# A change to a kernel

A Trainium2 kernel in raw Bass. Each change is traced through the code before it is run; then its result is given, and at the end why.

## The inputs

From the reference program:

~~~python
D_MODEL = 1024
BATCH = 1
SEQ = 1024
DEPTH = 2
DEC_BATCH = 8
DEC_SEQ = 4
PAST_LEN = 2048
PAGE_SIZE = 128
D_MIX = D_MODEL
H_A = 4
W_A = (3 * D_MIX) // 8
DV_A = W_A // H_A
DK_A = DV_A // 2
CHUNK_A = 128
POOL_WINDOWS = (2, 4, 8, 16)
G_B = 4
W_B = D_MIX // 4
CG_B = W_B // G_B
POOL_HIST = 15
DH_C = 64
W_C = D_MIX - W_A - W_B
H_C = W_C // DH_C
Q_BLOCK = 128
D_FF = 4 * D_MODEL
EPS = 1e-6
FGATE_BIAS_C = 3.0
IN_SIZES = (H_A * DK_A, H_A * DK_A, W_A, H_A, H_A, W_A, W_B, W_C, W_C, W_C, H_C)
N_IN = H_A * DK_A * 2 + W_A * 2 + H_A * 2 + W_B + W_C * 3 + H_C
kernel_name = "hymba_mlstm_pool_fox_decode_step"
_drawn_inputs = setup_inputs
def setup_inputs(seed: int = 0) -> dict:
    key = jax.random.key(seed)
    ks = jax.random.split(key, 26)
    f32 = jnp.float32
    def nrm(k, shape, s):
        return jax.random.normal(k, shape, f32) * s
    n_pages = PAST_LEN // PAGE_SIZE
    n_phys = (5 * DEC_BATCH * n_pages + 3) // 4
    page_table = jax.random.permutation(ks[0], n_phys)[:DEC_BATCH * n_pages].reshape(DEC_BATCH, n_pages).astype(jnp.int32)
    off_fa = col_offset(4)
    off_fc = col_offset(10)
    gate_off = jnp.zeros((N_IN,), f32)
    gate_off = gate_off.at[off_fa:off_fa + H_A].set(jnp.linspace(3.0, 6.0, H_A))
    gate_off = gate_off.at[off_fc:off_fc + H_C].set(FGATE_BIAS_C)
    return {
        "x_prompt": nrm(ks[1], (BATCH, SEQ, D_MODEL), 1.0),
        "x_sample": nrm(ks[2], (DEC_BATCH, DEC_SEQ, D_MODEL), 1.0),
        "c_prompt": nrm(ks[3], (BATCH, D_MODEL), 1.0),
        "c_sample": nrm(ks[4], (DEC_BATCH, D_MODEL), 1.0),
        "cache_k": nrm(ks[5], (DEPTH, n_phys, PAGE_SIZE, H_C, DH_C), 1.0),
        "cache_v": nrm(ks[6], (DEPTH, n_phys, PAGE_SIZE, H_C, DH_C), 1.0),
        "cache_logf": jax.nn.log_sigmoid(nrm(ks[7], (DEPTH, n_phys, PAGE_SIZE, H_C), 1.0) + FGATE_BIAS_C),
        "page_table": page_table,
        "state_C": nrm(ks[8], (DEPTH, DEC_BATCH, H_A, DV_A, DK_A), 0.1),
        "state_n": nrm(ks[9], (DEPTH, DEC_BATCH, H_A, DK_A), 0.1),
        "state_m": nrm(ks[10], (DEPTH, DEC_BATCH, H_A), 0.5),
        "state_pool": nrm(ks[11], (DEPTH, DEC_BATCH, POOL_HIST, W_B), 1.0),
        "w_ada": nrm(ks[12], (DEPTH, D_MODEL, 6 * D_MODEL), 0.5 * D_MODEL ** -0.5),
        "b_ada": nrm(ks[13], (DEPTH, 6 * D_MODEL), 0.02),
        "g_norm1": 1.0 + nrm(ks[14], (DEPTH, D_MODEL), 0.05),
        "g_norm2": 1.0 + nrm(ks[15], (DEPTH, D_MODEL), 0.05),
        "w_in": nrm(ks[16], (DEPTH, D_MODEL, N_IN), D_MODEL ** -0.5),
        "b_in": nrm(ks[17], (DEPTH, N_IN), 0.02) + gate_off[None, :],
        "g_head_a": 1.0 + nrm(ks[18], (DEPTH, H_A, DV_A), 0.05),
        "w_pool": nrm(ks[19], (DEPTH, G_B, CG_B, CG_B), CG_B ** -0.5),
        "s_pool": 1.0 + nrm(ks[20], (DEPTH, W_B), 0.1),
        "w_out": nrm(ks[21], (DEPTH, D_MIX, D_MODEL), D_MIX ** -0.5),
        "w_up": nrm(ks[22], (DEPTH, D_MODEL, D_FF), D_MODEL ** -0.5),
        "w_down": nrm(ks[23], (DEPTH, D_FF, D_MODEL), D_FF ** -0.5),
        "g_final": 1.0 + nrm(ks[24], (D_MODEL,), 0.05),
    }
def setup_inputs(seed=0):
    import zlib
    import numpy as np
    out = dict(_drawn_inputs(seed))
    spreads = {}
    factors = {'cache_logf': 4.945, 'g_head_a': 8.0, 's_pool': 3.16}
    for name, (base, spread) in spreads.items():
        noise = np.random.default_rng([zlib.crc32(name.encode()), seed]).standard_normal(out[name].shape)
        drawn = base * np.exp(spread * noise) if base else spread * noise
        out[name] = __import__('jax').numpy.asarray(drawn.astype(out[name].dtype))
    for name, factor in factors.items():
        out[name] = (out[name] * factor).astype(out[name].dtype)
    return out
~~~

## The kernel

This version passes the check below. Parts that the changes do not touch are left out, as marked.

~~~python
import numpy as np
import concourse.bass as bass
from concourse import mybir
from concourse.alu_op_type import AluOpType as ALU
F32, F32R, I32, BF16 = mybir.dt.float32, mybir.dt.float32r, mybir.dt.int32, mybir.dt.bfloat16
ACT = mybir.ActivationFunctionType
AXX = mybir.AxisListType.X
P = 128
LAYERS, DM, DFF = 2, 1024, 4096
SEQ, NB, NT = 1024, 8, 4
NS = NB * NT
TOK = SEQ + NS
NCH, CW = 3, TOK // 3
KT = DM // P
CH = SEQ // P
# ... lines 16 to 21 left out
FF_GROUPS = DFF // DM
EPS = 1e-6
BIG = 1e30
QA, KA, VA, GT, OA, U, QC, KC, VC, NF = 0, 2, 4, 7, 8, 11, 13, 16, 19, 22
# ... lines 26 to 38 left out
def trunk(nc, xT, cT, consts, suffix, params, g_final, w_first, first_params, w_ada, next_params, w_in, w_out, w_ff, state, hist, kv, lfT, pages,
# ... lines 40 to 51 left out
    ROW = TOK * 4
# ... lines 53 to 65 left out
    aH = tile("aH", [P, KT, TOK], aH0, F32R)
    aL = tile("aL", [P, KT, TOK], aL0, F32R)
    F = tile("F", [P, NF, TOK], F0)
    x = tile("x", [P, KT, TOK], F0)
    hH = tile("hH", [P, KT, TOK], F0 + 2 * KT * ROW, F32R)
    hL = tile("hL", [P, KT, TOK], F0 + KT * ROW, F32R)
# ... lines 72 to 86 left out
    def sem(name):
        if name not in named:
            named[name] = nc.alloc_semaphore(name)
            sems.append(named[name])
        return named[name]
    def c(name, rows=P):
        return con[0:rows, CONST[name]]
# ... lines 94 to 103 left out
    def chain_on(eng, done, base=0):
# ... lines 105 to 140 left out
    a_done, a_taken, a_folded, a_moved, a_padded = (sem(f"start_ada_{n}") for n in ("done", "taken", "folded", "moved", "padded"))
# ... lines 142 to 176 left out
    def modulate(act, N, sc, sh, tiles=range(KT)):
# ... lines 178 to 185 left out
        nc.vector.tensor_tensor(aL[:, k, 0:SEQ], plain[k % 4][:], aH[:, k, 0:SEQ].bitcast(F32), ALU.subtract).then_inc(N["low"], 1)
# ... lines 187 to 208 left out
    def stream(name, source, spot=lambda n: n % 2, home=lambda n: (whi[n % 2], wlo[n % 2]), freed=lambda n: NCH * (n - 1) if n >= 2 else 0, landed_before=0):
# ... lines 210 to 223 left out
        def split_low(dve, n):
            wh, wl = home(n)
            dve.wait_ge(s["high"], n + 1)
            nc.vector.tensor_tensor(wl[:], raw[spot(n)][:], wh[:].bitcast(F32), ALU.subtract).then_inc(s["split"], 1)
        return s, load, split_high, split_low
    def part_product(p, part, k, high, low, home=None):
        wh, wl = home or (whi[p], wlo[p])
        for w, a in ((wh, high), (wh, low), (wl, high)):
            last = nc.tensor.matmul(PS[:, 3 * p + part, 0:CW], w[:, k, :], a[:, k, part * CW:(part + 1) * CW],
                                    start=k == 0 and w is wh and a is high, stop=k == KT - 1 and w is wl)
        return last
    def panel(pe, s, n, high, low, beside=None, after=None):
        pe.wait_ge(s["split"], n + 1)
        for part in range(NCH):
# ... lines 238 to 246 left out
    def panel_by_tile(pe, s, n, high, low, tile_ready, beside=None, after=None):
# ... lines 248 to 256 left out
        last.then_inc(s["done"], NCH)
        if after:
            after(n)
    def panel_pair(pe, s, N, high, low):
        for k in range(KT):
            pe.wait_ge(N["low"], k + 1)
            if k == 0:
                for p in range(2):
                    pe.wait_ge(s["split"], p + 1)
# ... lines 266 to 268 left out
            for p in range(2):
                for part in range(NCH - 1 if k == 0 else 0, NCH):
                    last = part_product(p, part, k, high, low)
                if k == KT - 1:
                    last.then_inc(s["done"], NCH)
    def emptied_panel(act, s, n, func):
        act.wait_ge(s["done"], NCH * (n + 1))
        if n >= 2:
            act.wait_ge(s["used"], n - 1)
        nc.scalar.activation(three(ev[n % 2][:]), banks(n % 2), func).then_inc(s["room"], NCH)
    def add_residual(dve, link, s, n, gate, j):
        t = ev[n % 2]
        dve.wait_ge(s["room"], NCH * (n + 1))
# ... lines 282 to 291 left out
    i_par = sem("in_parameters")
# ... lines 293 to 297 left out
    with nc.Block() as block:
# ... lines 299 to 418 left out
        def _(dve):
# ... lines 420 to 462 left out
            dve.wait_ge(i_w["split"], 1)
# ... lines 464 to 467 left out
        S = {}
# ... lines 469 to 481 left out
    def phase_norm(S, N, first, dest, sc, sh):
# ... lines 483 to 505 left out
        def root(act, ph):
            act.wait_ge(N["summed"], first + ph + 1)
            nc.scalar.activation(S[f"roots{ph}"][:], PS[:, 6, 0:WIDE[ph] // 4], ACT.Sqrt, bias=c("eps")).then_inc(N["rooted"], 1)
# ... lines 509 to 523 left out
        def low(dve, ph, k):
            dve.wait_ge(N["high"], KT * (first + ph) + k + 1)
            r = prompt(ph)
            nc.vector.scalar_tensor_tensor(dl[:, k, r], buffer(ph, k)[:, 0:tokens(ph)], mod[:, sh + k, 0:1], dh[:, k, r].bitcast(F32),
                                           ALU.add, ALU.subtract).then_inc(N["low"], 1)
        def samples(dve, link):
# ... lines 530 to 537 left out
            nc.vector.tensor_tensor(dl[:, :, SEQ:TOK], few_[:], dh[:, :, SEQ:TOK].bitcast(F32), ALU.subtract).then_inc(N["few"], 1)
# ... lines 539 to 548 left out
    ORDER = PANEL_ROWS
    NPAN = len(ORDER)
# ... lines 551 to 588 left out
    def projection(l):
        begun = l > 0
        s, load, split_high, split_low = stream("in", lambda n: w_in[l * NPAN + n:l * NPAN + n + 1], spot=lambda n: n % 2 if n < 6 else 0,
                                                freed=lambda n: 5 if n == 2 else NCH * (n - 1) if n >= 2 else 0, landed_before=2 if begun else 0)
        N = norm("norm1", ROOTS + HALVES)
        sums, spread, root_part, invert_part, _, high_part, _, finish_norm = phase_norm(SB, N, -1, (aH, aL), SC1, SH1)
        biased, spilled, gated, zeroed, par_loaded = (sem(f"in_{n}") for n in ("biased", "spilled", "gated", "zeroed", "parameters"))
        logs_done, rows_done, exped, turned_rows, cols_done = (sem(f"rows_{n}") for n in ("logs", "ready", "exp", "turned", "columns"))
        row_store, pool_load, pool_store, late_load, late_store = (sem(f"in_{n}") for n in ("rows_out", "history", "pool_out", "state", "late_out"))
        averaged, pooled, mixed_pool, tails = (sem(f"pool_{n}") for n in ("averaged", "product", "moved", "tails"))
        names = ("query", "scores", "maxima", "clipped", "exp", "masked", "weighted", "out", "decay", "scaled", "values", "valued",
                 "keys", "update", "state", "moved", "squares", "rooted", "normal", "heads", "joined")
# ... lines 601 to 606 stand in the diff
        Z = F[:, GT, :]
        ada_loaded = [sem(f"ada_loaded{i}") for i in range(3)]
        ada_rows, ada_taken, ada_folded, ada_moved, ada_clean = (sem(f"ada_{n}") for n in ("rows", "taken", "folded", "moved", "clean"))
        CONDS = 48
# ... lines 611 to 613 left out
        else:
            first_cond, groups = G1, [(at_, range(3 * i, 3 * i + 3)) for i, at_ in enumerate((1, 4, 6, 9, 11, 14, 16, 19))]
            loads_at = {2: (0,), 5: (1,), 6: (2, 3), 7: (4, 5), 8: (6,), 9: (7,)}
        rows_after = {at_: g for g, (at_, _) in enumerate(groups)}
        fold_after = {at_ + 2: g for g, (at_, _) in enumerate(groups)}
        condition = lambda i: w_ada[bass.ds(l * CONDS + i, 1)].rearrange("a p k n -> (a p) k n") if begun else \
# ... lines 620 to 623 left out
        with nc.Block() as block:
            @block.sync
            def _(sp):
                if begun:
                    sp.dma_start(par[:], params[bass.ds(l, 1)].rearrange("a p n -> (a p) n")).then_inc(par_loaded, 16)
                sp.dma_start(x_spill, x[:]).then_inc(spilled, 16)
                with nc.allow_non_contiguous_dma(reason="rows of 15"):
                    for j in range(2):
                        sp.dma_start(ext[:, j, :, 0:HIST], hist[bass.ds(l, 1), :, j].rearrange("a p b n -> (a p) b n")).then_inc(pool_load, 16)
# ... lines 633 to 636 left out
                for n in range(2, NPAN):
# ... lines 638 to 643 left out
                    if n == 8:
                        sp.wait_ge(rows_done, 2)
                        sp.dma_start(o_lf[bass.ds(l, 1)].rearrange("a p n -> (a p) n"), LC[0:HC, :]).then_inc(row_store, 16)
                        sp.dma_start(o_m[bass.ds(l, 1)].rearrange("a p n -> (a p) n"), mtrow[0:HA, SEQ - 1:SEQ]).then_inc(row_store, 16)
                        with nc.allow_non_contiguous_dma(reason="32 values"):
                            sp.dma_start(o_ms[bass.ds(l, 1)].rearrange("a p n -> (a p) n"), sam(mtrow)[:, :, NT - 1]).then_inc(row_store, 16)
                        sp.wait_ge(tails, 1)
                        sp.dma_start(o_pool[bass.ds(l, 1)].rearrange("a p b n -> (a p) b n"), tail[:]).then_inc(pool_store, 16)
                        for j in range(2):
                            sp.dma_start(o_pools[bass.ds(l, 1), :, j].rearrange("a p b n -> (a p) b n"), ext[:, j, :, NT:NT + HIST]).then_inc(pool_store, 16)
                sp.wait_ge(S["query"], CH + 1)
                sp.wait_ge(S["scaled"], CH + 1)
                sp.dma_start(C0[:], state[bass.ds(l, 1)].rearrange("a p b n -> (a p) b n")).then_inc(late_load, 16)
                sp.wait_ge(S["state"], CH)
                for e in range(2):
                    sp.dma_start(o_C[bass.ds(l, 1), 64 * e:64 * e + 64].rearrange("a p b n -> (a p) b n"),
                                 CT[64 * e:64 * e + 64].rearrange("p (b e) n -> p b e n", e=2)[:, :, e]).then_inc(late_store, 16)
                sp.wait_ge(s["room"], NCH * 18)
                sp.dma_start(o_k[bass.ds(l, 1)].rearrange("a p b n -> (a p) b n"), F[:, KC:KC + 3, :]).then_inc(late_store, 16)
                sp.wait_ge(S["state"], CH + 1)
                sp.dma_start(o_Cs[bass.ds(l, 1)].rearrange("a p b n -> (a p) b n"), C0[:]).then_inc(late_store, 16)
# ... lines 665 to 674 stand in the diff
            @block.gpsimd
            def _(pool):
                def mask(u):
# ... lines 678 to 682 left out
                if begun:
                    pool.sem_inc(s["high"], 2)
# ... lines 685 to 692 left out
                pool.wait_ge(s["room"], NCH)
                nc.gpsimd.tensor_copy(F[32:32 + HA, GT, :], F[96:96 + HA, QA, :]).then_inc(gated, 1)
                pool.wait_ge(gated, 1)
                nc.gpsimd.tensor_copy(F[0:HA, GT, :], F[32:32 + HA, QA, :]).then_inc(gated, 1)
                pool.wait_ge(gated, 2)
                pool.wait_ge(s["room"], 2 * NCH)
                nc.gpsimd.tensor_copy(F[64:64 + HC, GT, :], F[32:32 + HC, QA + 1, :]).then_inc(gated, 1)
# ... lines 700 to 711 left out
                pool.wait_ge(pool_store, 48)
                pool.wait_ge(s["split"], 6)
# ... lines 714 to 731 left out
            def _(pe):
                def third(n, part):
                    if part == 0:
                        pe.wait_ge(s["split"], n + 1)
                    pe.wait_ge(s["room"], (NCH * (n - 1) if n > 2 else 0) + part + 1)
                    for k in range(KT):
                        for w, a in ((whi[n % 2], aH), (whi[n % 2], aL), (wlo[n % 2], aH)):
                            last = nc.tensor.matmul(PS[:, part, 0:CW], w[:, k, :], a[:, k, part * CW:(part + 1) * CW],
                                                    start=k == 0 and w is whi[n % 2] and a is aH, stop=k == KT - 1 and w is wlo[n % 2])
                    last.then_inc(s["done"], 1)
                def turn_rows():
# ... lines 743 to 745 left out
                    pe.wait_ge(s["room"], 2 * NCH)
# ... lines 747 to 760 left out
                def begin(u):
                    ch, n = UNITS[u]
                    t0 = ch * P
                    if u == 0:
                        pe.wait_ge(s["room"], NCH * START)
# ... lines 766 to 842 left out
                def turn_values(t):
                    n = min(P, TOK - t * P)
                    if t == 0:
                        pe.wait_ge(s["room"], NCH * NPAN)
# ... lines 847 to 850 left out
                    for j in range(3):
                        last = nc.tensor.transpose(PS[0:n, (3 + t) % 8, j * P:(j + 1) * P], F[:, VC + j, t * P:t * P + n], ident)
                    last.then_inc(cacheable, 1)
                def condition_rows(g):
                    if g:
                        pe.wait_ge(ada_taken, g)
                    for at_, i in enumerate(groups[g][1]):
                        pe.wait_ge(ada_loaded[i % 3], 16 * (i // 3 + 1))
                        for k in range(KT):
                            q = k % 4
                            last = nc.tensor.matmul(PS[32 * q:32 * q + 9, 6, P * at_:P * at_ + P], cs[:, k, :], wad[i % 3][:, k, :],
                                                    start=k < 4, stop=k >= 4, skip_group_check=True)
                        last.then_inc(ada_rows, 1)
                def fold_rows(g):
                    pe.wait_ge(ada_taken, g + 1)
                    for at_, i in enumerate(groups[g][1]):
                        nc.tensor.matmul(PS[:, 7, 16 * i:16 * i + 9], mid_rows[:, P * at_:P * at_ + P], c("fold"), start=True, stop=True)\
                            .then_inc(ada_folded, 1)
                def conditions(at_):
                    if at_ in fold_after:
                        fold_rows(fold_after[at_])
                    if at_ in rows_after:
                        condition_rows(rows_after[at_])
# ... lines 874 to 888 stand in the diff
                    panel_pair(pe, s, N, aH, aL)
                nc.tensor.matmul(PS[:, 6, 0:3 * P], ident, con[:, CONST["head"]][:, 0:3 * P], start=True, stop=True).then_inc(ada_clean, 1)
                pe.wait_ge(ada_clean, 1)
                for n in range(2, NPAN):
                    u = n - START
                    third(n, 0)
                    conditions(3 * (n - 2))
                    if n == 6:
# ... lines 897 to 905 stand in the diff
                    if u == CH + 2:
                        finish(CH)
                    third(n, 2)
# ... lines 909 to 916 left out
            def _(act):
                def emptied(n, part):
                    r = ORDER[n]
                    act.wait_ge(s["done"], NCH * n + part + 1)
                    nc.scalar.activation(F[:, r, part * CW:(part + 1) * CW], PS[:, part, 0:CW], ACT.Sigmoid if OA <= r < OA + 3 else ACT.Identity,
                                         scale=con[:, CONST["scale"].start + r:CONST["scale"].start + r + 1],
                                         bias=par[:, PARAM["b_in"].start + r:PARAM["b_in"].start + r + 1]).then_inc(s["room"], 1)
                def emptied_first(n):
                    r = ORDER[n]
                    act.wait_ge(s["done"], 5 + n)
                    nc.scalar.activation(three(F[:, r, :]), banks(n), ACT.Identity, scale=con[:, CONST["scale"].start + r:CONST["scale"].start + r + 1],
                                         bias=par[:, PARAM["b_in"].start + r:PARAM["b_in"].start + r + 1]).then_inc(s["room"], NCH)
                def pool_moved(j):
                    act.wait_ge(pooled, j + 1)
                    nc.scalar.activation(three(F[:, U + j, :]), PS[:, 3:6, 0:CW], ACT.Identity, scale=par[:, PARAM["pool"]][:, j:j + 1]).then_inc(mixed_pool, 1)
# ... lines 932 to 941 left out
                def root_heads(u):
                    ch, n = UNITS[u]
                    act.wait_ge(S["squares"], u + 1)
                    nc.scalar.activation(small[0:n, 3, :], small[0:n, 2, :], ACT.Sqrt, scale=1.0 / DV, bias=c("eps")[0:n]).then_inc(S["rooted"], 1)
# ... lines 946 to 951 left out
                def decay(u):
# ... lines 953 to 955 left out
                    nc.scalar.activation(v_, v_, ACT.Exp, scale=-1.0).then_inc(S["exp"], 1)
# ... lines 957 to 987 left out
                for n in range(2, NPAN):
# ... lines 989 to 993 left out
                    if n == 14:
                        act.wait_ge(row_store, 48)
# ... lines 996 to 1012 left out
                    if n == 6:
                        act.wait_ge(turned_rows, 1)
                        act.wait_ge(s["split"], 6)
# ... lines 1016 to 1021 left out
                    if n == 4:
                        act.wait_ge(rows_done, 2)
                        nc.scalar.activation(R3[64:64 + HA, :], mtrow[0:HA, :], ACT.Exp, scale=-1.0).then_inc(exped, 1)
                        act.wait_ge(rows_done, 3)
                        nc.scalar.activation(R3[32:32 + HA, :], R3[32:32 + HA, :], ACT.Exp).then_inc(exped, 1)
                        nc.scalar.activation(arow[0:HA, :], arow[0:HA, :], ACT.Exp).then_inc(exped, 1)
# ... lines 1028 to 1036 left out
            def _(dve):
# ... lines 1038 to 1052 left out
                def maxima():
# ... lines 1054 to 1071 left out
                    nc.vector.tensor_tensor(w[:, SEQ:TOK].rearrange("p (b t) -> p b t", b=NB), sam(R3), end(sam(Mrow), NB, NT),
                                            ALU.subtract).then_inc(rows_done, 1)
# ... lines 1074 to 1076 left out
                    nc.vector.tensor_tensor(sam(arow), per_token(m0), sam(Mrow), ALU.subtract).then_inc(rows_done, 1)
                def two_parts(row, parts):
# ... lines 1079 to 1083 left out
                    dve.sem_inc(rows_done, 1)
# ... lines 1085 to 1089 left out
                def averages(j):
                    if j == 0:
                        dve.wait_ge(s["room"], 4 * NCH)
# ... lines 1093 to 1095 left out
                        nc.vector.tensor_copy(tail[:], F[:, U:U + 2, SEQ - HIST:SEQ]).then_inc(tails, 1)
# ... lines 1097 to 1119 left out
                    dve.sem_inc(averaged, 1)
# ... lines 1121 to 1225 left out
                if begun:
                    dve.sem_inc(s["split"], 2)
# ... lines 1228 to 1249 left out
                for n in range(START, NPAN):
# ... lines 1251 to 1274 left out
                    if u == CH + 1:
                        dve.wait_ge(S["joined"], CH)
                        for j in range(3):
                            link(nc.vector.tensor_tensor(F[:, OA + j, 0:SEQ], F[:, OA + j, 0:SEQ], F[:, VA + j, 0:SEQ], ALU.mult))
# ... lines 1279 to 1283 left out
                dve.wait_ge(S["joined"], CH + 1)
                link(nc.vector.tensor_tensor(F[:, OA:OA + 3, SEQ:TOK], F[:, OA:OA + 3, SEQ:TOK], F[:, VA:VA + 3, SEQ:TOK], ALU.mult))
                for t in range(1, TT, 2):
                    m = min(P, TOK - t * P)
# ... lines 1288 to 1293 stand in the diff
    VC0 = F0 + VC * ROW
    Fb = tile("Fb", [P, 2, SEQ], VC0)
    Trow = [[tile(f"Trow{s}{e}", [P, SEQ], W0 + 4096 * (2 * s + e)) for e in range(2)] for s in range(2)]
    PT = [tile(f"PT{i}", [P, 4, P], a) for i, a in enumerate([W0 + 16384 + 2048 * i for i in range(4)] + [VC0 + 8192, VC0 + 10240])]
# ... lines 1298 to 1312 left out
    low = tile("low", [P, 2 * NB], G0 + 1152)
# ... lines 1314 to 1321 left out
    share = tile("share", [NB, P], T1 + 12160)
# ... lines 1323 to 1336 left out
    def page_in(sp, l, n, page):
        step = n // GP
        sp.dma_start(KVp[n % (GP * RING)][:], kv[bass.ds(l, 1), bass.ds(page, 1)].rearrange("a c p n -> (a c p) n")).then_inc(sem(f"fox_kv{step % RING}"), 16)
# ... lines 1340 to 1373 left out
            for a in range(chunks(u)):
                piece[u, e, a] = len(piece)
    piece_user = [u for u, e, a in piece]
    def attention(l):
# ... lines 1378 to 1385 stand in the diff
        def is_full(eng, key):
            eng.wait_ge(S["filled"], index[key] + 1)
        def is_empty(eng, key):
            i = index[key]
            eng.wait_ge(S[slots[i][1]], emptied[i])
# ... lines 1391 to 1393 left out
        with nc.Block() as block:
            @block.sync
            def _(sp):
                def sums_of(b):
                    rows = past_sums[bass.ds(l, 1), :, b].rearrange("a r (o n) -> (a r) o n", o=1).to_broadcast([32, NT, PAST // 4])
# ... lines 1399 to 1421 left out
            def _(pool):
# ... lines 1423 to 1433 left out
                for j in range(3):
                    pool.wait_ge(S["cumulated"], j + 1)
                    nc.gpsimd.tensor_tensor(cum[:, :, j + 1], cum[:, :, j], cum[:, :, j + 1], ALU.add).then_inc(S["cumulated"], 1)
                    for e in range(2):
                        r = hp(e)
                        h = 2 * j + e
                        nc.gpsimd.tensor_copy(Qb[r, :, j, h * NT:(h + 1) * NT], F[r, QC + j, SEQ:TOK].rearrange("p (b t) -> p b t", b=NB))\
# ... lines 1441 to 1448 left out
                for i in range(NU):
# ... lines 1450 to 1454 left out
                        pool.wait_ge(S["past_exp"], b + 1)
                        nc.gpsimd.tensor_copy(PN[:, b, NT * b:NT * b + NT], LFb[b % 3][:, QW - NT:QW]).then_inc(S["pad"], 1)
                    if part == 1 and b + 1 < NB:
# ... lines 1458 to 1463 stand in the diff
                    nc.gpsimd.tensor_copy(whi[n][:], raw[n][:]).then_inc(out_high, 1)
            @block.tensor
            def _(pe):
# ... lines 1467 to 1474 left out
                def query_key(i):
# ... lines 1476 to 1479 left out
                    for half in range(qb // 4 + 1):
                        m = min(512, n - 512 * half)
                        for e in range(2):
                            nc.tensor.matmul(PS[:, 2 * e + half, 0:m], F[hp(e), QC + j, qb * P:(qb + 1) * P],
                                             F[hp(e), KC + j, 512 * half:512 * half + m], start=True, stop=half < qb // 4)
# ... lines 1485 to 1577 left out
                def turn_weights():
# ... lines 1579 to 1581 left out
                    nc.tensor.transpose(PS[:, bank[key], 0:NB], share[:], ident[0:NB, 0:NB]).then_inc(S["filled"], 1)
# ... lines 1583 to 1618 left out
            def turned_copy(eng, copy, name, u):
                for e in range(2):
                    for a in range(chunks(u)):
                        key = ("turned", u, e, a)
# ... lines 1623 to 1628 stand in the diff
                            copy(PT[at_ % 6][:, 0:m, :], PS[:, bank[key], 0:m * P].rearrange("p (k n) -> p k n", k=m)).then_inc(S[name], 1)
            @block.vector
            def _(dve):
                link = chain_on(dve, S["chain"])
                def forget(j):
                    for half in range(2):
# ... lines 1635 to 1641 stand in the diff
                def lows(i):
                    j, qb = units[i]
                    n = (qb + 1) * P
# ... lines 1645 to 1674 left out
                def new_turned(b, at_):
                    if b >= 2:
                        is_full(dve, ("past mixed", b - 2))
                    return nc.vector.tensor_copy(PTn[b % 2][:], PS[0:NS, at_, 2 * P:3 * P]).then_inc(S["new_out"], 1)
                def take_inverse(u, at_):
                    return nc.vector.tensor_copy(norms[u % 2][:], PS[:, at_, P:2 * P])
                def mixed(u):
# ... lines 1682 to 1689 left out
                    nc.vector.tensor_tensor(F[:, QC + j, qb * P:(qb + 1) * P], PS[:, bank[key], 0:P], norms[u % 2][:], ALU.mult).then_inc(S["dve"], 1)
# ... lines 1691 to 1700 left out
                def gather_stats():
# ... lines 1702 to 1706 left out
                    nc.vector.tensor_tensor(four(share[:]), wide_top, four(both[:, 0, :]), ALU.subtract).then_inc(S["gap"], 1)
                    dve.wait_ge(S["share"], 1)
# ... lines 1709 to 1711 left out
                    nc.vector.tensor_tensor(four(share[:]), four(share[:]), wide_top, ALU.mult).then_inc(S["weights"], 1)
                def pick_weights():
# ... lines 1714 to 1719 left out
                    dve.sem_inc(S["dve"], 1)
# ... lines 1721 to 1727 left out
                for i in range(NU + 2):
# ... lines 1729 to 1742 left out
                        take_inverse(0, bank["new turned", 0]).then_inc(S["dve"], 1)
                    if i >= 2:
                        mixed(i - 2)
# ... lines 1746 to 1751 stand in the diff
                        gather_stats()
                    if i == LAST + 1:
                        pick_weights()
                    if i == LAST + 2:
                        is_full(dve, ("mixed", max(u for at_, u in enumerate(piece_user) if at_ % 6 < 2)))
                        dve.wait_ge(out_high, 1)
                        nc.vector.tensor_tensor(wlo[0][:], raw[0][:], whi[0][:].bitcast(F32), ALU.subtract).then_inc(out_split, 1)
                        picked_out()
            @block.scalar
            def _(act):
                copy = lambda out, in_: nc.scalar.activation(out, in_, ACT.Copy)
                def forget(j):
                    for half in range(2):
# ... lines 1765 to 1771 stand in the diff
                def exps(i, e):
                    n = (units[i][1] + 1) * P
                    act.wait_ge(S["low"], 2 * i + e + 1)
                    nc.scalar.activation(Trow[i % 2][e][:, 0:n], Trow[i % 2][e][:, 0:n], ACT.Exp, scale=-1.0,
                                         bias=lowest[:, i % 4, e:e + 1], accum_out=sums[:, i % 4, e:e + 1]).then_inc(S["exp"], 1)
                def past_exp(b):
                    act.wait_ge(S["min"], b + 1)
                    act.wait_ge(S["fill"], b + 1)
                    nc.scalar.activation(LFb[b % 3][:], LFb[b % 3][:], ACT.Exp, scale=-1.0, bias=low[:, b:b + 1],
                                         accum_out=low[:, NB + b:NB + b + 1]).then_inc(S["past_exp"], 1)
                def past_turned(b):
                    key = ("past turned", b)
                    is_full(act, key)
# ... lines 1785 to 1790 stand in the diff
                            forget(i // CH)
                        exps(i, 0)
                    b, part = divmod(i, 3)
# ... lines 1794 to 1803 left out
                    if i == LAST:
                        act.wait_ge(S["gap"], 1)
                        nc.scalar.activation(share[:], share[:], ACT.Exp).then_inc(S["share"], 1)
    def out_and_mlp(l):
        up = lambda g, j: KT + 2 * KT * g + j
        down = lambda g, j: KT + 2 * KT * g + KT + j
        NP = KT + 2 * KT * FF_GROUPS
# ... lines 1811 to 1834 left out
        s, load, split_high, split_low = stream("ff", lambda n: w_out[l * KT + n:l * KT + n + 1] if n < KT else
# ... lines 1836 to 1838 left out
        N = norm("norm2", SUMS + ROOTS + HALVES)
        reload, high, late_high, mixed, chain, residual, stored = (sem(f"out_{n}") for n in
# ... lines 1841 to 1845 left out
        ada_single = sem("ada_loaded_single")
        ada_rows, ada_taken, ada_folded, ada_moved, ada_clean, nxt_loaded = (sem(f"ada_{n}") for n in ("rows", "taken", "folded", "moved", "clean", "next"))
# ... lines 1848 to 1853 left out
        with nc.Block() as block:
            @block.sync
            def _(sp):
# ... lines 1857 to 1859 left out
                for n in range(2, AHEAD):
# ... lines 1861 to 1868 left out
                    if n == KT:
                        sp.wait_ge(s["split"], KT)
# ... lines 1871 to 1881 left out
            def _(pool):
                def mix_high(part, k):
                    nc.gpsimd.tensor_copy(hH[:, k, cut(part)], F[:, MIX[k], cut(part)]).then_inc(late_high, 1)
# ... lines 1885 to 1893 left out
            def _(pe):
# ... lines 1895 to 1908 left out
                def third(n, part, operands, tile_ready=None, half=None):
                    for k in range(KT):
                        if tile_ready:
                            tile_ready(k)
                        last = part_product(n % 2, part, k, *operands, home(n))
                        if half and k == 4:
                            half()
                    last.then_inc(s["done"], 1)
                def by_phases(run, operands, ready):
                    n0 = START_OF[run]
                    sums, spread = (mid, end)[run][0:2]
                    if run:
                        pe.wait_ge(s["split"], n0 + 1)
                        pe.wait_ge(s["room"], NCH * (n0 - 1))
# ... lines 1923 to 1926 left out
                        last.then_inc(s["done"], 2)
# ... lines 1928 to 1930 left out
                    for j, part in wide:
                        pe.wait_ge(s["split"], n0 + j + 1)
                        if j >= 2:
                            pe.wait_ge(s["room"], NCH * n0 + 2 * (j - 1))
                        elif run:
                            pe.wait_ge(s["room"], NCH * (n0 - 1 + j))
                        third(n0 + j, part, operands, (lambda k: ready(part, k)) if j == 0 else None)
                    for j in range(KT):
                        if j == 0:
                            ready(NCH - 1, KT - 1)
                        if j >= 2:
                            pe.wait_ge(s["room"], NCH * n0 + 2 * KT + j - 1)
                        third(n0 + j, NCH - 1, operands)
                        if j == 0:
                            pe.wait_ge(N["added"], (KT - 2) * (2 * run + 1))
                            pe.wait_ge(N["squared"], KT * (2 * run + 1))
                            pe.wait_ge(s["room"], NCH * n0 + 2 * KT)
# ... lines 1948 to 1954 left out
                by_phases(0, (hH, hL), lambda part, k: pe.wait_ge(mixed, KT * part + k + 1))
                for part in range(NCH):
                    if part == NCH - 1:
                        pe.wait_ge(N["few"], 1)
                    for n in (up(0, 0), up(0, 1)):
                        pe.wait_ge(s["split"], n + 1)
                        pe.wait_ge(s["room"], NCH * KT)
                        if part == 0 and n == up(0, 1):
                            pe.wait_ge(N["low"], KT)
                        third(n, part, (hH, hL), (lambda k: pe.wait_ge(N["low"], (KT if part == NCH - 1 else 0) + k + 1)) if part != 1 and n == up(0, 0) else None,
# ... lines 1965 to 1969 left out
                for g in range(FF_GROUPS):
                    for j in range(0 if g else 2, KT):
                        panel(pe, s, up(g, j), hH, hL, condition_rows, fold_rows)
                    if g == last_group:
                        by_phases(1, (aH, aL), lambda part, k: pe.wait_ge(s["used"], up(g, k) + 1))
# ... lines 1975 to 1980 stand in the diff
                            panel_by_tile(pe, s, down(g, 0), aH, aL, lambda k: pe.wait_ge(s["used"], up(g, k) + 1), condition_rows, fold_rows)
                        else:
                            panel(pe, s, down(g, j), aH, aL, condition_rows, fold_rows)
            @block.scalar
            def _(act):
# ... lines 1986 to 1990 left out
                def empty(run, ph, j):
# ... lines 1992 to 1997 left out
                    if ph == 0:
                        act.wait_ge(s["done"], NCH * START_OF[run] + wide_done(run, j))
                        nc.scalar.activation(ev[n % 2][:, COLS[0]].rearrange("p (c n) -> p c n", c=2), PS[:, b0:b0 + 2, 0:CW], ACT.Copy)\
                            .then_inc(s["room"], 2)
                    else:
                        act.wait_ge(s["done"], NCH * START_OF[run] + 2 * KT + j + 1)
                        nc.scalar.activation(ev[n % 2][:, COLS[1]], PS[:, b0 + 2, 0:CW], ACT.Copy).then_inc(s["room"], 1)
# ... lines 2005 to 2014 left out
                def by_phases(run):
                    root, tile_high = (mid, end)[run][2], (mid, end)[run][5]
                    for ph in range(2):
                        for j in range(KT):
# ... lines 2019 to 2021 left out
                            if j:
                                square_part(run, ph, j - 1)
                            if ph and not (run and last_layer):
# ... lines 2025 to 2031 stand in the diff
                mid[2](act, 1)
                for k in range(KT):
                    mid[5](act, 1, k)
                for g in range(FF_GROUPS):
                    for j in range(KT):
                        n = up(g, j)
                        take_rows(n)
                        act.wait_ge(s["done"], third_done(n))
                        act.wait_ge(s["used"], n - 1)
                        nc.scalar.activation(three(ev[n % 2][:]), banks(n % 2), ACT.Relu).then_inc(s["room"], NCH)
# ... lines 2042 to 2049 left out
            def _(dve):
# ... lines 2051 to 2063 left out
                def mix_low(part, k):
# ... lines 2065 to 2068 left out
                    nc.vector.tensor_tensor(hL[:, k, cut(part)], F[:, MIX[k], cut(part)], hH[:, k, cut(part)].bitcast(F32), ALU.subtract).then_inc(mixed, 1)
                def residual_part(run, ph, j):
# ... lines 2071 to 2074 left out
                    dve.wait_ge(s["room"], NCH * START_OF[run] + (2 * (j + 1), 2 * KT + j + 1)[ph])
# ... lines 2076 to 2102 left out
                def by_phases(run):
# ... lines 2104 to 2106 left out
                    for ph in range(2):
                        for j in range(KT):
# ... lines 2109 to 2119 left out
                            if ph == 0:
                                if run == 0 and j < KT // 2:
                                    mix_low(2, 2 * j)
                                    mix_low(2, 2 * j + 1)
                                if j + 2 < KT:
                                    split_low(dve, START_OF[run] + j + 2)
                            if ph and j in (1, 2) and not final:
# ... lines 2127 to 2136 stand in the diff
                dve.sem_inc(s["used"], KT)
                mid[3](dve, 1)
                mid[7](dve, link)
                for g in range(FF_GROUPS):
                    for j in range(KT):
# ... lines 2142 to 2144 left out
                        if n == KT:
                            split_low(dve, n + 2)
                        dve.wait_ge(s["room"], NCH * (n + 1))
                        link(nc.vector.tensor_tensor(aH[:, j, :], t, t, ALU.mult))
                        link(nc.vector.tensor_tensor(t, t, t, ALU.mult))
                        nc.vector.tensor_tensor(aL[:, j, :], t, aH[:, j, :].bitcast(F32), ALU.subtract).then_inc(s["used"], 1)
                        if n > KT:
                            split_low(dve, n + 2)
# ... lines 2153 to 2310 left out
~~~

## The check

Each version is built for the chip and then run in the instruction-level simulator with its race detector on. The run must end, and the outputs must be finite and agree with the reference within bounds. A version can fail by a data race, a semaphore race, a deadlock, NaN or inf, wrong values, a read of memory that it has not written, or a refusal by the build. The simulator fills memory that was never written with NaN and refuses most reads of bytes that still belong to an earlier tile. The race detector takes semaphore waits and drains, with what follows from them, as order. Queue order serves between TensorE's matmuls and transposes, except in the row-tile case below; on another engine it does not order a compute instruction's write after an earlier compute instruction's read, whatever the distance. It also counts as data races, when nothing orders them, two engines on one PSUM bank and 32-partition quadrant, reads included; two matmuls from different row tiles of one tiling mode into one bank and quadrant; and two Pool instructions in which different Q7 cores both read or both write the same 16 partitions, the cores being counted from each operand's start partition. A wait on an engine's compute instruction covers its earlier compute instructions. Most reads of SBUF or PSUM bytes last written under another tensor's name are refused, padding included.

## Change 1, to the kernel above

~~~diff
--- before.py
+++ after.py
@@ -601,6 +601,7 @@
         S = {n: sem(f"unit_{n}") for n in names}
         chain = sem("in_chain")
         cached, cacheable = sem("in_values_moved"), sem("in_values_turned")
+        value_rows = (row_store, row_store, pool_store)
         sam = lambda t, r=HA: t[0:r, SEQ:TOK].rearrange("p (b t) -> p b t", b=NB)
         pro = lambda t, r=HA: t[0:r, 0:SEQ].rearrange("p (b t) -> p b t", b=CH)
         hp = lambda h: slice(64 * (h % 2), 64 * (h % 2) + 64)
@@ -665,10 +666,14 @@
                 for n, page in enumerate([page_number(sp, n) for n in range(len(early))]):
                     page_in(sp, l, n, page)
                 first_numbers.update({n: page_number(sp, n) for n in range(len(early), PAGES)})
+                def values_rows(j):
+                    sp.wait_ge(s["room"], NCH * (NPAN - 2 + j))
+                    sp.dma_start(o_v[bass.ds(l, 1), :, j].rearrange("a p n -> (a p) n"), F[:, VC + j, :]).then_inc(value_rows[j], 16)
+                values_rows(0)
+                values_rows(1)
                 sp.wait_ge(s["done"], NCH * NPAN)
                 page_in(sp, l, len(early), first_numbers[len(early)])
-                sp.wait_ge(s["room"], NCH * NPAN)
-                sp.dma_start(o_v[bass.ds(l, 1)].rearrange("a p b n -> (a p) b n"), F[:, VC:VC + 3, :]).then_inc(row_store, 16)
+                values_rows(2)
                 for n in range(len(early) + 1, 2 * GP + 1):
                     page_in(sp, l, n, first_numbers[n])
                 sp.wait_ge(late_store, 64)
@@ -874,15 +879,16 @@
                 if begun:
                     pe.wait_ge(s["split"], 2)
                     sums(pe, 1)
+                    pe.sem_inc(s["done"], 1)
                     for part in range(NCH):
                         if part == NCH - 1:
                             pe.wait_ge(N["few"], 1)
-                        for n in range(2):
+                        for n in range(0 if part else 1, 2):
                             for k in range(KT):
                                 if part == NCH - 1 and n == 0:
                                     pe.wait_ge(N["low"], k + 1)
                                 last = part_product(n, part, k, aH, aL)
-                                if part == 0 and n == 0 and k == 5:
+                                if part == 0 and k == 5:
                                     spread(pe, 1)
                             last.then_inc(s["done"], 1)
                 else:
@@ -897,9 +903,9 @@
                         turn_rows()
                     if 0 <= u <= CH:
                         begin(u)
+                    third(n, 1)
                     if u == CH + 3:
                         turn_heads(CH)
-                    third(n, 1)
                     conditions(3 * (n - 2) + 1)
                     if 1 <= u <= CH:
                         turn_heads(u - 1)
@@ -1288,6 +1294,7 @@
                     dve.wait_ge(cacheable, t + 1)
                     nc.vector.tensor_copy(vC[0:m, t, :], PS[0:m, (3 + t) % 8, 0:384])
     MIX = (OA, OA + 1, OA + 2, U, U + 1, QC, QC + 1, QC + 2)
+    MIXED_EARLY = 2
     PAIRS, QW = HC // 2, PAST // 4 + NT
     GP = 4
     STEPS = PAGES // GP
@@ -1378,8 +1385,10 @@
         names = ("filled", "act", "dve", "qk", "low", "exp", "inverted", "new_out", "chain", "zero", "query", "cumulated", "fill", "min", "past_exp", "pad",
                  "past_mixed", "gap", "share", "weights", "selected", "masks", "rows")
         S = {n: sem(f"fox_{n}") for n in names}
-        values_out = sem("in_rows_out")
+        values_out, last_values_out = sem("in_rows_out"), sem("in_pool_out")
         out_loaded, out_high, out_split = [sem(f"ff_loaded{n}") for n in range(2)], sem("ff_high"), sem("ff_split")
+        mix_high, mix_low = sem("out_mix_high"), sem("out_mix_split")
+        mix_tile = lambda t, k: t[:, k, 0:CW]
         lfl = [sem(f"fox_sums{i}") for i in range(3)]
         kvl = [sem(f"fox_kv{i}") for i in range(RING)]
         hp = lambda e: slice(64 * e, 64 * e + 64)
@@ -1458,6 +1467,10 @@
                         fill(b + 1)
                     if i in (2, CH + 2):
                         spread_rows(i // CH + 1)
+                    if i in (2 * CH + 2, 2 * CH + 4):
+                        pool.wait_ge(S["low"], 4 * CH)
+                        k = (i - 2 * CH) // 2 - 1
+                        nc.gpsimd.tensor_copy(mix_tile(hH, k), mix_tile(F, MIX[k])).then_inc(mix_high, 1)
                 for n in range(2):
                     pool.wait_ge(out_loaded[n], 16)
                     is_full(pool, ("turned", NU - 1, n, chunks(NU - 1) - 1))
@@ -1623,6 +1636,9 @@
                         if slots[index[key]][1] == name:
                             is_full(eng, key)
                             at_ = piece[u, e, a]
+                            if at_ in (4, 5):
+                                eng.wait_ge(values_out, 80)
+                                eng.wait_ge(last_values_out, 64)
                             if at_ >= 6:
                                 is_full(eng, ("mixed", piece_user[at_ - 6]))
                             m = min(4, units[u][1] + 1 - 4 * a)
@@ -1635,7 +1651,7 @@
                         key = ("forget", j, 0, half)
                         is_full(dve, key)
                         if j == 0 and half == 0:
-                            dve.wait_ge(values_out, 64)
+                            dve.wait_ge(values_out, 80)
                         if j and half == 0:
                             dve.wait_ge(S["low"], 2 * CH * j)
                         nc.vector.tensor_copy(Fb[:, 0, half * 512:(half + 1) * 512], PS[:, bank[key], :]).then_inc(S["dve"], 1)
@@ -1746,6 +1762,10 @@
                     if i < NU:
                         dve.wait_ge(S["exp"], 2 * i + 2)
                         invert(i)
+                    if i in (2 * CH + 4, 2 * CH + 6):
+                        k = (i - 2 * CH) // 2 - 2
+                        dve.wait_ge(mix_high, k + 1)
+                        nc.vector.tensor_tensor(mix_tile(hL, k), mix_tile(F, MIX[k]), mix_tile(hH, k).bitcast(F32), ALU.subtract).then_inc(mix_low, 1)
                     if i == 0:
                         new()
                     if i == LAST:
@@ -1765,7 +1785,7 @@
                         key = ("forget", j, 1, half)
                         is_full(act, key)
                         if j == 0 and half == 0:
-                            act.wait_ge(values_out, 64)
+                            act.wait_ge(values_out, 80)
                         if j and half == 0:
                             act.wait_ge(S["low"], 2 * CH * j)
                         copy(Fb[:, 1, half * 512:(half + 1) * 512], PS[:, bank[key], :]).then_inc(S["act"], 1)
@@ -1785,6 +1805,7 @@
                     if b >= 2:
                         is_full(act, ("past mixed", b - 2))
                     copy(PTs[b % 2][:], PS[:, bank[key], :].rearrange("p (k n) -> p k n", k=GP)).then_inc(S["act"], 1)
+                nc.scalar.activation(share[0:1, 0:1], c("eps", 1), ACT.Exp)
                 for i in range(NU + 2):
                     if i < NU:
                         if i % CH == 0:
@@ -1975,6 +1996,11 @@
                         if last_layer:
                             late_sums(1)
                             end[1](pe, 1)
+                        else:
+                            pe.wait_ge(s["split"], NP + 1)
+                            for k in range(KT):
+                                pe.wait_ge(N["low"], 2 * KT + k + 1)
+                                part_product(0, 0, k, aH, aL)
                         continue
                     for j in range(KT):
                         if j == 0:
@@ -2025,7 +2051,7 @@
                                 for k in tiles_beside.get(j, ()):
                                     tile_high(act, 0, k)
                         square_part(run, ph, KT - 1)
-                for k in range(KT):
+                for k in range(MIXED_EARLY, KT):
                     nc.scalar.activation(hH[:, k, cut(0)], F[:, MIX[k], cut(0)], ACT.Copy).then_inc(high, 1)
                 nc.scalar.activation(SA["spare"][:], c("eps"), ACT.Sqrt)
                 by_phases(0)
@@ -2127,10 +2153,9 @@
                                 split_low(dve, START_OF[run] + KT + j - 1)
                     if not final:
                         low(dve, 0, KT - 1)
-                for k in range(KT):
+                for k in range(MIXED_EARLY, KT):
                     mix_low(0, k)
-                    if k == 3:
-                        split_low(dve, 1)
+                split_low(dve, 1)
                 for k in range(KT):
                     mix_low(1, k)
                 by_phases(0)
~~~

### Trace

1. The hunks in order.
 - `value_rows` is a tuple of existing semaphores.
 - SP splits the `o_v` store into three row stores on `row_store`, `row_store`, `pool_store`.
 - PE in `projection` (when `begun`) adds `pe.sem_inc(s["done"], 1)` and skips panel 0 part 0. `spread` moves into panel 1.
 - `third(n, 1)` goes ahead of `turn_heads(CH)`.
 - `MIXED_EARLY = 2`.
 - `attention` gets names for `in_pool_out`, `out_mix_high`, `out_mix_split`.
 - Pool copies two `hH` tiles at two values of i, and DVE forms two `hL` tiles.
 - `turned_copy` gains two waits for `at_` 4 and 5; the `forget` waits go from 64 to 80.
 - ACT adds one Exp into `share[0:1, 0:1]`.
 - PE at the end of `out_and_mlp` adds `part_product(0, 0, k, aH, aL)`.
 - Two loops in the out block start at 2, and `split_low(dve, 1)` moves after its loop.

2. Store counts. `row_store` gets three increments at n == 8 (48) and now two more, so 80. `pool_store` gets one `o_pool` and two `o_pools` (48) plus one, so 64. Both new thresholds, `wait_ge(values_out, 80)` and `wait_ge(last_values_out, 64)`, are the full totals, so no partial DMA count can meet them.

3. Could the new increments meet the older waits for 48? `act.wait_ge(row_store, 48)` stands in ACT's loop at n == 14. `values_rows(0)` waits for `room` at `NCH * (NPAN - 2)`, which ACT raises after panel 14, so that wait has passed. `pool.wait_ge(pool_store, 48)` precedes Pool's wait on split 6, and `values_rows(2)` waits for `room` at `NCH * NPAN`. Pool's following work is left out. Pool is the engine that holds `mask` and that bumps `s["high"]`, and the late panels stand behind units, so nothing printed leaves the wait open to the fourth store.

4. Is each row complete when stored? The rows listed, without GT, number 2+2+3+3+2+3+3+3 = 21. `o_k` waits for 18 panels, which leaves 18, 19 and 20 for VC. For j = 0, 1, 2 the waits are 19, 20 and 21 panels, one after each VC panel. `PANEL_ROWS` itself is not printed. The shape `[1, P, TOK]` becomes `[P, TOK]` on both sides.

5. Who reuses the VC bytes? ROW is 1056*4 = 4224. Row 0 is 0..4224, row 1 is 4224..8448, row 2 is 8448..12672 from `VC0`. `Fb` takes 0..8192, so rows 0 and 1, guarded by 80. `PT[4]` takes 8192..10240, so rows 1 and 2; `PT[5]` takes 10240..12288, row 2. Both get the two waits at their first write, and `at_` 10 and beyond follow through `is_full(("mixed", ...))`. Closed by `if at_ in (4, 5):`.

6. SP order: `values_rows(0)` and `(1)` come before `s["done"]` at `NCH * NPAN`. The panel loads are already issued in the loop to NPAN, so PE and ACT reach those room counts without SP. No cycle is visible.

7. The product carried over the block boundary. PE finishes `by_phases(1, ...)`, then waits for split `NP + 1`. DVE reaches that at ph 1, j == 1, through `split_low(dve, START_OF[run] + KT + j - 1)`, which is n = NP = 72, an even panel. `projection` uses `whi[0]`, `wlo[0]` for panel 0 with split preset to 2, the same home.

8. Is bank 0 free at that moment? ACT's ph 0 reads banks `b0:b0 + 2`, so bank 0 for even panels. PE waits for `N["low"]` at `2 * KT + k + 1`: 17 first, 21 at k = 4, 24 last. With mid taking 1..16, these are the end norm's phase 0 tiles. That norm needs sums over all eight residual tiles, and each residual waits for ACT's `room` of its ph 0. So every ph 0 read of bank 0 is complete. Phase 1 reads only `b0 + 2`. The `first` value of `end` is in left-out lines; the factors `2 * run + 1` elsewhere fit it.

9. Operands: part 0 is columns 0..352 and phase 0 is two parts, 0..704, so `aH` and `aL` are whole there. `low` waits on `N["high"]`, which also covers ACT's write of `aH`. PE has no later duty in this block that DVE would need before `low(dve, 0, KT - 1)`; sums of phase 1 are in `projection`. No deadlock.

10. Does bank 0 survive? `sums` goes to bank 6, as `root` reads `PS[:, 6, ...]`. Spread formerly ran with bank 0 mid-accumulation, so it does not use it; the condition rows use 6 and 7. The next writer is `third(2, 0)` after `room`. The PSUM page of the Trainium skill says data and bits persist across executes, so the block boundary does not clear them.

11. `done` order in `projection`: sem_inc gives 1, panel 1 part 0 gives 2, part 1 gives 3 and 4, part 2 gives 5 and 6. `emptied_first` waits 5 and 6 as before, and the fifth comes from a matmul. The TensorE page says matmuls complete in program order, so the early `sem_inc` cannot release a reader too soon. `spread` is still called once, at n = 1, k = 5.

12. `third(n, 1)` before `turn_heads(CH)`: it waits for `room` of panel n-1, part 1, which ACT empties in an earlier trip. Heads of unit CH feed `joined` at CH + 1, awaited by DVE after its loop. No cycle appears.

13. Early mix. At i = 18, k = 0; at i = 20, k = 1. `hH` starts at F row 16 = KC, so tiles 0 and 1 overwrite columns 0..352 of KC and KC+1. Are these keys still read? `S["low"]` at 4*CH = 32 means units 0..15, all of j = 0 and 1, were taken out of PSUM, so their matmuls ended. Sample keys lie at columns from 1024. `o_k` is covered by `late_store` 64. DVE's lows up to unit 15 lie before i = 18, so the wait is reachable.

14. `hL` starts at row 8 = OA, so `hL[:, k]` is in place over `MIX[k]`, rows 8 and 9. DVE runs at i = 20 (k = 0) and 22 (k = 1) after `wait_ge(mix_high, k + 1)`, which covers Pool's read and the value of `hH`. Pool's trips 18 and 20 lie two ahead, so DVE's stall is finite. All operands are SBUF and start at partition 0.

15. Counts in the out block: `high` and `mixed` lose two increments each there, while PE still awaits `KT * part + k + 1`. They come back only if left-out names at `sem(f"out_{n}")` are `mix_high` and `mix_split`; `sem` returns the same object for the same name. The tuple is not printed, and the attention names carry that very prefix. Then 2 + 6 = 8 in each. `split_low(dve, 1)` later delays panel 1.

16. The Exp into `share`: the input is a constant, the output one SBUF float, finite. DVE overwrites `share` at LAST after waiting on later `S["exp"]` increments of ACT, which cover the earlier instruction. No printed tile shares `T1 + 12160`.

17. Weighing: no fault is found in the printed lines. The riskiest access is PE's early write into bank 0, closed by `pe.wait_ge(N["low"], 2 * KT + k + 1)`; the names in step 15 are the residual doubt, which would be a deadlock. The forecast is a pass.

Verdict before the run: it passes the check (chance of passing: 80 in 100).

### Result

The version passed the check. It also gave the right result on a Trainium2 chip.

## Why change 1 passed

A near version deadlocked:

~~~text
DeadlockException: Deadlock detected!
simulate(): machine quiescent with 40 timeline(s) still parked — deadlock:
  core 0 I-15026: parked on SemWait { wait: SyncWait { sync_type: semaphore, id: 245, ant_name: Some("norm2_low"), wait_mode: sem_ge_imm, wait_value: Some(25), wait_reg: None }, receive_overhead_ns: 29 }
  core 0 I-150
~~~

From that version to this one:

~~~diff
--- before.py
+++ after.py
@@ -2000,5 +2000,5 @@
                             pe.wait_ge(s["split"], NP + 1)
                             for k in range(KT):
-                                pe.wait_ge(N["low"], 3 * KT + k + 1)
+                                pe.wait_ge(N["low"], 2 * KT + k + 1)
                                 part_product(0, 0, k, aH, aL)
                         continue
~~~

The likeliest place to break was PE's new head start on the next layer's first panel, at the end of `out_and_mlp`. It must not read `aH` and `aL` before the closing norm has written them, and it must not wait for more tiles than this block makes.

`low(dve, ph, k)` raises `N["low"]` once per tile and phase. The middle norm gives 2*8 = 16. The closing norm gives 8 more in phase 0, ending with `low(dve, 0, KT - 1)`. In a layer that is not the last, its phase 1 belongs to the next `projection`, which calls `sums(pe, 1)` and `spread(pe, 1)`. So this block tops out at 24, and `pe.wait_ge(N["low"], 2 * KT + k + 1)` asks for 17 to 24. Part 0 reads columns 0 to 352, inside phase 0's 0 to 704.

The near version asked for `3 * KT + k + 1`, first 25. Its message shows exactly that: a wait on `norm2_low` with value 25. PE parks, so the block cannot end, and the next `projection` counts phase 1 on the semaphores of `norm("norm1", ...)`: nothing raises `norm2_low` to 25 while PE waits. The rule is from the code: a semaphore wait must be met by increments reachable before it. The base of the closing norm stands in left-out lines; 16 + 8 is a count from the printed ones, and it agrees with the message.

The trace in hindsight. The forecast was right. Step 8 decided it, with "17 first, 21 at k = 4, 24 last", and step 9 added that PE owes DVE nothing before the last `low`. 

Steps 3, 4, 8 and 15 rested partly on left-out lines: Pool's loop, `PANEL_ROWS`, the closing norm's base and `b0`, and the tuple of `out_` names. The pass settles step 15's doubt: the early mixes must count toward the waits of the out block, or those would fall two short. It also settles, for the simulator, step 3's question about the fourth store on `in_pool_out`. The correct chip result stands beside this as a separate observation.

To carry over. When work is pulled ahead across a block boundary, count how far its semaphore rises within that block; a wait for the phase made only in the next block deadlocks.
